# A change to a kernel

A Trainium2 kernel in raw Bass. Each change is traced through the code before it is run; then its result is given, and at the end why.

## The inputs

From the reference program:

~~~python
D_MODEL = 1024
BATCH = 1
SEQ = 256
DEPTH = 1
N_META = 16
BLOCK = 128
PAD_FRONT = BLOCK - N_META
N_HEADS = 8
QK_NOPE = 64
QK_ROPE = 32
V_DIM = 64
Q_LORA = 256
KV_LORA = 128
ROPE_THETA = 10000.0
ATTN_SCALE = (QK_NOPE + QK_ROPE) ** -0.5
ATTN_WIDTH = N_HEADS * V_DIM
CONV_DIM = 512
CONV_GROUPS = 8
CONV_W = 3
MIX_WIDTH = ATTN_WIDTH + CONV_DIM
IN_COLS = Q_LORA + KV_LORA + QK_ROPE + 3 * CONV_DIM
SPLITS = [Q_LORA, Q_LORA + KV_LORA, Q_LORA + KV_LORA + QK_ROPE,
          Q_LORA + KV_LORA + QK_ROPE + CONV_DIM, Q_LORA + KV_LORA + QK_ROPE + 2 * CONV_DIM]
N_GROUPS = 4
EXPERTS_PER_GROUP = 8
N_EXPERTS = N_GROUPS * EXPERTS_PER_GROUP
TOP_K = 2
D_FF = 256
EPS = 1e-6
NEG_INF = -1e30
CHUNK = 64
Q_BLOCK = 128
DA_HEADS = 4
DA_HEAD_DIM = 64
DA_V_DIM = 2 * DA_HEAD_DIM
DA_WIDTH = DA_HEADS * DA_V_DIM
ALIBI_MAX = 8.0
RET_HEADS = 4
RET_QK_DIM = 64
RET_V_DIM = 128
RET_WIDTH = RET_HEADS * RET_V_DIM
MIX_WIDTH_2 = DA_WIDTH + RET_WIDTH
DA_V_COLS = DA_WIDTH
def setup_inputs(seed=0):
    out = dict(first_inputs(seed))
    for name, value in second_inputs(seed + 1).items():
        if name != "x":
            out[name + "_2"] = value
    return out
def setup_inputs(seed=0):
    import zlib
    import numpy as np
    out = dict(_drawn_inputs(seed))
    spreads = {}
    factors = {'b_group_router': 3.972,
     'attn_norm_g_2': 2.908,
     'da_lambda_q2_2': 7.501,
     'da_lambda_k2_2': 5.629,
     'da_subln_g_2': 7.81,
     'ffn_norm_g_2': 3.974,
     'router_group_b_2': 8.0,
     'router_expert_b_2': 8.0,
     'final_norm_g_2': 8.045,
     'da_lambda_q1_2': 8.0}
    for name, (base, spread) in spreads.items():
        noise = np.random.default_rng([zlib.crc32(name.encode()), seed]).standard_normal(out[name].shape)
        drawn = base * np.exp(spread * noise) if base else spread * noise
        out[name] = __import__('jax').numpy.asarray(drawn.astype(out[name].dtype))
    for name, factor in factors.items():
        out[name] = (out[name] * factor).astype(out[name].dtype)
    return out
~~~

## The kernel

This version passes the check below. Parts that the changes do not touch are left out, as marked.

~~~python
from contextlib import ExitStack
import numpy as np
import concourse.bass as bass
from concourse import mybir
ALU = mybir.AluOpType
ACT = mybir.ActivationFunctionType
F32 = mybir.dt.float32
I32 = mybir.dt.int32
F32R = mybir.dt.float32r
AX = mybir.AxisListType.X
P = 128
D = 1024
KC = D // P
TOK = 256
TT = TOK // P
META = 16
COLS = META + TOK
# ... lines 18 to 20 left out
QK = NOPE + ROPE
QL, KVL = 256, 128
# ... lines 23 to 26 left out
DH = 4
# ... lines 28 to 30 left out
LN_GAMMA = [float(np.log1p(-np.exp2(-5.0 - h))) for h in range(DH)]
SLOPES = [float(np.exp2(-8.0 * (h + 1) / DH)) for h in range(DH)]
GROUPS, PER_GROUP, EXPERTS = 4, 8, 32
CAP = 64
SLOTS = 2 * TOK
PAIRS = EXPERTS // 2
MAX_ROUNDS = TOK // CAP
RING = 12
CH = 2048
def stream_of_phase_one(t):
# ... lines 41 to 47 left out
    block(w_in, ZC + CONV, ZC + 2 * CONV)
    out.append((t["w_uq"][0].rearrange("(p c) n -> p c n", c=2), (2, HEADS * QK)))
    out.append((t["w_ukv"][0].rearrange("p (c n) -> p c n", c=1), (1, HEADS * (NOPE + VD))))
    block(w_in, ZC + 2 * CONV, ZC + 3 * CONV)
# ... lines 52 to 60 stand in the diff
    w_out = t["w_out_2"][0].rearrange("(c p) n -> p c n", p=P)
    out = []
    for b in range(6):
        for k in range(0, KC, 4):
            out.append((w_in[:, k:k + 4, 512 * b:512 * b + 512], (4, 512)))
# ... lines 66 to 83 left out
def two_block_kernel(nc, t, out):
    ctx = ExitStack()
    with ctx:
# ... lines 87 to 108 left out
        def ev(name):
            name = SHARED[name][0] if name in SHARED else name
            if name not in events:
                events[name] = ctx.enter_context(nc.semaphore(name))
            return events[name]
        def nth(name, n):
            if (name, n) in LAST_CHUNK:
                return chunk_used, LAST_CHUNK[name, n]
            return ev(name), (SHARED[name][1] if name in SHARED else 0) + n
        ring = sb("ring", [P, RING, CH])
        h = sb("h", [P, TT, D])
        xs = sb("xs", [P, TT, D])
        xT = sb("xT", [P, KC, COLS])
        gain_row = sb("gain_row", [P, D])
        ident = sb("ident", [P, P])
        ones = sb("ones", [P, P])
        before = sb("before", [P, P])
# ... lines 126 to 132 left out
        iota = sb("iota", [P, CAP])
# ... lines 134 to 141 left out
        ps = ctx.enter_context(nc.psum_tensor("ps", [P, 8, 512], F32))
# ... lines 143 to 162 left out
        rstd = tiny(3)
# ... lines 164 to 166 left out
        fine_root = tiny(4)
        fine_r = tiny(2, 2)
# ... lines 169 to 174 left out
        lam_a = tiny(2)
        lam_b = tiny(2)
# ... lines 177 to 203 left out
        with nc.sbuf_tensor("work", [P, 17664], F32) as work:
            pass
        UNDER = 12288
# ... lines 207 to 216 left out
        mix = a(TT, D)
# ... lines 218 to 233 left out
        from_one_i = pr.rearrange("p a b c -> p (a b c)")[:, 0:SLOTS].bitcast(I32)
        m = carve(work)
        xgP = m(KC, SLOTS + CAP)
        xg2 = m(2, KC, P)
        sil = m(512)
# ... lines 239 to 244 stand in the diff
        routed = m(TT, EXPERTS)
        mask1 = m(TT, EXPERTS)
        mask2 = m(TT, EXPERTS)
# ... lines 248 to 260 stand in the diff
        onehot = exact(TT, SLOTS)
        y_high = exact(D, start=0)
        y_low = exact(D)
        scat = exact(TT, P)
        assert UNDER + parts.shape[1] <= 17664
# ... lines 266 to 281 left out
        landed = [ctx.enter_context(nc.semaphore(f"landed{s}")) for s in range(RING)]
        chunk_used = ev("chunk_used")
        phase_one = stream_of_phase_one(t)
# ... lines 285 to 290 left out
        TURN = {"m1": 1, "m2": 2}
        EARLIER = {"m1": 0, "m2": PAIRS}
        n = len(phase_one)
        for cfg, after in zip(moes, (phase_two, [])):
# ... lines 295 to 317 left out
        def _(sp):
            def load(n0, spec, turn, per_turn):
                src, shape = spec
                n_free = n0 - RING + 1
# ... lines 322 to 327 stand in the diff
            for j, spec in enumerate(phase_one):
                load(j, spec, 0, 0)
            for cfg, rest in zip(moes, (phase_two, [])):
                tag = cfg["tag"]
                for p0, turns in LOOPS:
                    if turns == 1:
# ... lines 334 to 340 stand in the diff
                            specs = pair_chunks(cfg["gate"], cfg["up"], cfg["down"], cfg["ff"], i * 2 + (p0 + k))
                            for j, spec in enumerate(specs):
                                load(cfg["base"] + (p0 + k) * cfg["per"] + j, spec, i, 2 * cfg["per"])
                sp.wait_ge(ev("rounds"), TURN[tag])
                extra, earlier_x = extra_rounds(sp, tag)
                with sp.If(extra > 0):
                    with sp.Fori(0, extra) as r:
                        with sp.Fori(0, PAIRS) as q:
                            specs = pair_chunks(cfg["gate"], cfg["up"], cfg["down"], cfg["ff"], q)
                            for j, (src, shape) in enumerate(specs):
                                if j % 2 == 0:
                                    sp.wait_ge(ev(f"{tag}_x_used"), (r * PAIRS + q) * cfg["per"] + j)
                                dst = spare[j % 2][:, 0:shape[0] * shape[1]].rearrange("p (a b) -> p a b", b=shape[1])
                                sp.dma_start(dst, src).then_inc(ev(f"{tag}_x_landed{j % 2}"), 16)
                for j, spec in enumerate(rest):
                    load(cfg["next"] + j, spec, 0, 0)
            for tt in range(TT):
                sp.wait_ge(ev("result"), tt + 1)
                sp.dma_start(out[0, tt * P:(tt + 1) * P, :], xs[:, tt, :]).then_inc(ev("stored"), 16)
            sp.wait_ge(ev("stored"), 16 * TT)
# ... lines 361 to 366 left out
        def _(pool):
            def keep_where(v, op, fill, base, pattern, mult):
                return pool.affine_select(out=v, in_=v, compare_op=op, fill=fill, base=base, pattern=pattern,
                                          channel_multiplier=mult)
            pool.memset(ident[:, :], 0.0).then_inc(ev("g0"), 1)
# ... lines 372 to 375 left out
            keep_where(ident[:, :], ALU.not_equal, 1.0, 0, [[-1, P]], 1).then_inc(ev("tables_ready"), 1)
            keep_where(before[:, :], ALU.is_ge, 0.0, -1, [[1, P]], -1).then_inc(ev("tables_ready"), 1)
            keep_where(mask, ALU.is_ge, NEG, META + P, [[-1, COLS]], 1).then_inc(ev("tables_ready"), 1)
            pool.iota(iota_i[:, :], pattern=[[1, CAP]], base=0, channel_multiplier=0).then_inc(ev("tables_ready"), 1)
            pool.iota(pos_i[:, 3:4], pattern=[[1, 1]], base=0, channel_multiplier=1).then_inc(ev("tables_ready"), 1)
            pool.iota(from_one_i, pattern=[[1, SLOTS]], base=1, channel_multiplier=0).then_inc(ev("tables_ready"), 1)
# ... lines 382 to 398 left out
            def squares_sum(src, dst, waits, tag, done):
                n = 0 if tag == "conv" else 2 * CC - 2
                for c in range(CC):
# ... lines 402 to 406 left out
                    if c:
                        add = pool.tensor_tensor(dst, dst, sq[:, 2, :], ALU.add)
                        if c == CC - 1:
                            add.then_inc(ev(done), 1)
                            pool.wait_ge(*nth(done, 1))
                        else:
                            add.then_inc(ev("sq_step"), 1)
# ... lines 414 to 434 stand in the diff
                return ev(f"{cfg['tag']}_x_used"), n * cfg["per"] + j
            return chunk_used, n * cfg["per"] + (cfg["base"] + j)
        def moe_scalar(act, cfg):
            tag, ff, per = cfg["tag"], cfg["ff"], cfg["per"]
            gates = KC * ff // CH * 2
# ... lines 440 to 446 left out
            def bring(pair, buf, done):
                for e in range(2):
                    act.activation(xg2[:, buf, :, CAP * e:CAP * e + CAP], xgP[:, :, window(2 * pair + e)], ACT.Copy)\
                        .then_inc(done, 1)
            def pair(n, m, sfx="", bring_next=None):
                if bring_next is not None:
# ... lines 453 to 458 stand in the diff
                act.wait_ge(*products_done(cfg, m, per, sfx))
# ... lines 460 to 466 stand in the diff
                act.wait_ge(ev("xgP_odd"), 4 * turn + 2 * half + 2)
                act.activation(xg2[:, 0, 4 * half:4 * half + 4, CAP:2 * CAP], xgP[:, 4 * half:4 * half + 4, second],
                               ACT.Copy).then_inc(ev("xg"), 1)
# ... lines 470 to 475 stand in the diff
                    for k in range(2):
                        pair(first + p0 + k, p0 + k, "", (p0 + k + 1, (k + 1) % 2) if p0 + k + 1 < PAIRS else None)
                else:
# ... lines 479 to 481 left out
            act.wait_ge(ev("rounds"), TURN[tag])
# ... lines 483 to 490 left out
            act.wait_ge(ev("experts_summed"), earlier_x * 2 + extra * PAIRS + TURN[tag])
        def moe_vector(dve, cfg, chain):
            tag, ff, per = cfg["tag"], cfg["ff"], cfg["per"]
# ... lines 494 to 506 left out
            def take_gathered(f):
                dve.wait_ge(ev("gathered"), KC * (TURN[tag] - 1) + f + 1)
                dve.tensor_scalar(xgP[:, f, 0:SLOTS], ps[:, 4 + f % 4, :], gk[:, cfg["gains"], f:f + 1], None, ALU.mult)\
                    .then_inc(ev("xgP_even"), 1)
            def hidden(n, m, sfx=""):
                dve.wait_ge(ev(f"sil{sfx}"), n + 1)
                dve.wait_ge(*products_done(cfg, m, ups, sfx))
                dve.tensor_tensor(hs[:, 0:ff], sil[:, 0:ff], ps[:, 5, 0:ff], ALU.mult).then_inc(ev(f"h{sfx}"), 1)
# ... lines 515 to 530 left out
            def one_pair(p, n):
                build_weighted(p, n)
                hidden(n, p)
                take_scatter(n)
# ... lines 535 to 540 stand in the diff
            one_pair(0, EARLIER[tag])
            with dve.Fori(1, PAIRS) as p:
                one_pair(p, p + EARLIER[tag])
            dve.wait_ge(ev("rounds"), TURN[tag])
            extra, earlier_x = extra_rounds(dve, tag)
            with dve.If(extra > 0):
                with dve.Fori(0, extra) as r:
                    dve.wait_ge(ev("experts_summed"), r * PAIRS + (earlier_x * 2 + TURN[tag]))
# ... lines 549 to 560 left out
            dve.wait_ge(ev("experts_summed"), earlier_x * 2 + extra * PAIRS + TURN[tag])
        def moe_tensor(pe, cfg):
            tag, ff, per = cfg["tag"], cfg["ff"], cfg["per"]
            fc = ff // P
            rows_ = CH // ff
            turn_ = TURN[tag] - 1
            def gather():
                for f in range(KC):
# ... lines 569 to 575 stand in the diff
                        for tt in range(TT):
                            mm = pe.matmul(ps[:, 4 + f % 4, :], v[:, tt, f::KC].bitcast(F32R),
                                           onehot[:, tt, :].bitcast(F32R), start=(k + tt == 0), stop=(k + tt == 2))
                    mm.then_inc(ev("gathered"), 1)
            def gates_and_ups(get, used, n, odd, first=False, sfx=""):
# ... lines 581 to 583 left out
                for which in range(2):
                    for k0 in range(0, KC, rows_):
# ... lines 586 to 589 left out
                        for k in range(rows_):
                            for e in range(2):
                                slots = xg2[:, odd, k0 + k, CAP * e:CAP * e + CAP]
                                if first and e == 0:
                                    slots = xgP[:, k0 + k, 0:CAP]
                                mm = pe.matmul(ps[CAP * e:CAP * e + CAP, 4 + which, 0:ff], slots, chunks[e][:, k, :],
                                               start=(k0 + k == 0), stop=(k0 + k == KC - 1), skip_group_check=True)
                                if k == rows_ - 1:
# ... lines 598 to 603 stand in the diff
                    tr = pe.transpose(ps[:, 6, c * P:(c + 1) * P], hs[:, c:ff:fc], ident[:, :])
                tr.then_inc(ev(f"hTp{sfx}"), 1)
            def turn_weights(n, sfx=""):
                pe.wait_ge(ev(f"wonehot{sfx}"), n + 1)
                for tt in range(TT):
                    tr = pe.transpose(ps[:, 7, tt * P:(tt + 1) * P], wonehot[:, tt, :], ident[:, :])
                tr.then_inc(ev(f"scatp{sfx}"), 1)
            def down(get, used, j, n, sfx=""):
                pe.wait_ge(ev(f"hT{sfx}"), n + 1)
# ... lines 613 to 636 left out
            def two_pairs(q, q_first, turn, first):
                def getter(odd):
                    n0 = cfg["base"] + (2 * q_first + odd) * per
                    def get(j, shape):
                        views = []
                        for e in range(2):
                            slot, lap = (n0 + j + e) % RING, (n0 + j + e) // RING
                            pe.wait_ge(landed[slot], turn * (16 * (2 * per // RING)) + 16 * (lap + 1))
# ... lines 645 to 647 left out
                for odd in range(2):
                    n = q * 2 + (EARLIER[tag] + odd)
                    first_pair = first and not odd
                    if not first_pair:
# ... lines 652 to 663 stand in the diff
            two_pairs(0, 0, 0, True)
            with pe.Fori(0, PAIRS // 2 - 2) as i:
                two_pairs(i + 1, 1, i, False)
            two_pairs(PAIRS // 2 - 1, PAIRS // 2 - 1, 0, False)
# ... lines 668 to 670 left out
            pe.wait_ge(ev("rounds"), TURN[tag])
            extra, earlier_x = extra_rounds(pe, tag)
            with pe.If(extra > 0):
                with pe.Fori(0, extra) as r:
                    with pe.Fori(0, PAIRS) as q:
                        n = earlier_x * 2 + (r * PAIRS + q)
                        used = ev(f"{tag}_x_used")
                        def get(j, shape):
                            turn = r * PAIRS + q
                            for e in range(2):
                                pe.wait_ge(ev(f"{tag}_x_landed{e}"), (turn * (per // 2) + (j // 2 + 1)) * 16)
# ... lines 682 to 690 left out
        def route(dve, tag, chain):
            A = lg[:, :, 0:GROUPS]
            E = lg[:, :, GROUPS:36]
            def over(v, n):
                return v.unsqueeze(2).broadcast_to([P, TT, n])
            def first_of(values, top, hit, ids, lowest, mask_out, n):
                chain(dve.tensor_tensor(hit, values, over(top, n), ALU.is_ge))
                chain(dve.scalar_tensor_tensor(hit, hit, -64.0, ids, ALU.mult, ALU.add))
                chain(dve.tensor_reduce(lowest, hit, AX, ALU.min))
                chain(dve.tensor_tensor(mask_out, hit, over(lowest, n), ALU.is_equal))
            ids4 = iota[:, 0:GROUPS].unsqueeze(1).broadcast_to([P, TT, GROUPS])
            ids32 = iota[:, 0:EXPERTS].unsqueeze(1).broadcast_to([P, TT, EXPERTS])
            chain(dve.memset(first_slot[:, 0:1], 0.0))
            dve.wait_ge(ev("router_pe"), 3 * TURN[tag] - 1)
            chain(dve.tensor_copy(lg, ps[:, 7, 0:72].rearrange("p (t e) -> p t e", t=TT)))
            chain(dve.tensor_reduce(r_gmax, A, AX, ALU.max))
            dve.tensor_tensor(r_gd, A, over(r_gmax, GROUPS), ALU.subtract).then_inc(ev("router_diff"), 1)
            first_of(A, r_gmax, r_geq, ids4, r_gi, r_gm, GROUPS)
            chain(dve.tensor_scalar(r_pen, r_gm, 1.0, 1e30, ALU.subtract, ALU.mult))
            def grouped(v):
                return v.rearrange("p t (g e) -> p t g e", g=GROUPS)
            def per_group(v):
                return v.unsqueeze(3).broadcast_to([P, TT, GROUPS, PER_GROUP])
            chain(dve.tensor_tensor(grouped(em), grouped(E), per_group(r_gm), ALU.mult))
            chain(dve.tensor_tensor(grouped(em), grouped(em), per_group(r_pen), ALU.add))
            chain(dve.tensor_reduce(r_m1, em, AX, ALU.max))
            first_of(em, r_m1, e_t, ids32, r_i1, mask1, EXPERTS)
            chain(dve.scalar_tensor_tensor(em, mask1, -2e30, em, ALU.mult, ALU.add))
            chain(dve.tensor_reduce(r_m2, em, AX, ALU.max))
            dve.tensor_tensor(r_dd, r_m2, r_m1, ALU.subtract).then_inc(ev("router_diff"), 1)
            first_of(em, r_m2, e_t, ids32, r_i2, mask2, EXPERTS)
            dve.tensor_tensor(routed, mask1, mask2, ALU.add).then_inc(ev("routed"), 1)
        def weigh_experts(dve, tag, chain):
            def over(v, n):
                return v.unsqueeze(2).broadcast_to([P, TT, n])
            dve.wait_ge(ev("router_exp"), 2 * TURN[tag] - 1)
            chain(dve.tensor_reduce(r_gsum, r_ge, AX, ALU.add))
            chain(dve.reciprocal(r_gw, r_gsum))
            dve.wait_ge(ev("router_exp"), 2 * TURN[tag])
            chain(dve.tensor_scalar(r_e1, r_e, 1.0, None, ALU.add))
            chain(dve.reciprocal(r_w1, r_e1))
            chain(dve.tensor_tensor(r_w1, r_w1, r_gw, ALU.mult))
            chain(dve.tensor_tensor(r_w2, r_w1, r_e, ALU.mult))
            chain(dve.tensor_tensor(comb, mask1, over(r_w1, EXPERTS), ALU.mult))
            chain(dve.tensor_tensor(e_t, mask2, over(r_w2, EXPERTS), ALU.mult))
            chain(dve.tensor_tensor(comb, comb, e_t, ALU.add))
        def place(dve, tag, chain):
            dve.wait_ge(ev("router_pe"), 3 * TURN[tag])
            pos = ps[:, 7, 128:192].rearrange("p (t e) -> p t e", t=TT)
            chain(dve.tensor_tensor_scan(first_slot[:, 1:EXPERTS + 1], ones[:, 0:EXPERTS], ps[:, 7, 192:224], 0.0,
                                         ALU.mult, ALU.add))
            first = first_slot[:, 0:EXPERTS].unsqueeze(1).broadcast_to([P, TT, EXPERTS])
            chain(dve.scalar_tensor_tensor(slot_of, pos, 1.0, first, ALU.add, ALU.add))
            chain(dve.tensor_tensor(slot_of, slot_of, routed, ALU.mult))
            for tt in range(TT):
                chain(dve.max(top8[:, tt, :], slot_of[:, tt, :]))
            for tt in range(TT):
                chain(dve.tensor_scalar(onehot[:, tt, :].bitcast(F32R), from_one[:, :], top8[:, tt, 0:1], None,
                                        ALU.is_equal))
                dve.scalar_tensor_tensor(onehot[:, tt, :].bitcast(F32R), from_one[:, :], top8[:, tt, 1:2],
                                         onehot[:, tt, :], ALU.is_equal, ALU.add).then_inc(ev("onehot"), 1)
# ... lines 752 to 761 stand in the diff
            chain(dve.tensor_reduce(rnd[:, 3:4], rnd[:, 0:3], AX, ALU.add))
            dve.tensor_copy(rounds_i[:, TURN[tag] - 1:TURN[tag]], rnd[:, 3:4]).then_inc(ev("rounds"), 1)
        def route_scalar(act, tag):
            act.wait_ge(ev("router_pe"), 3 * TURN[tag] - 2)
            act.activation(lgT[0:36, :], ps[0:36, 6, 0:TOK], ACT.Identity, bias=br[:, :]).then_inc(ev("lgT"), 1)
            act.wait_ge(ev("router_diff"), 2 * TURN[tag] - 1)
            act.activation(r_ge, r_gd, ACT.Exp).then_inc(ev("router_exp"), 1)
            act.wait_ge(ev("router_diff"), 2 * TURN[tag])
            act.activation(r_e, r_dd, ACT.Exp).then_inc(ev("router_exp"), 1)
        def logits(pe, tag, tt):
            pe.wait_ge(ev("wr"), 32 * TURN[tag])
# ... lines 773 to 775 left out
            if tt:
                mm.then_inc(ev("router_pe"), 1)
        def turn_logits(pe, tag):
            pe.wait_ge(ev("lgT"), TURN[tag])
            for tt in range(TT):
                tr = pe.transpose(ps[:, 7, 36 * tt:36 * tt + 36], lgT[0:36, tt * P:(tt + 1) * P], ident[0:36, 0:36])
            tr.then_inc(ev("router_pe"), 1)
        def positions_of(pe, tag):
            pe.wait_ge(ev("routed"), TURN[tag])
            r0, r1 = routed[:, 0, :], routed[:, 1, :]
            pe.matmul(ps[:, 7, 128:160], before[:, :], r0, start=True, stop=True)
            pe.matmul(ps[:, 7, 160:192], before[:, :], r1, start=True, stop=False)
            pe.matmul(ps[:, 7, 160:192], ones[:, :], r0, start=False, stop=True)
            pe.matmul(ps[:, 7, 192:224], ones[:, :], r0, start=True, stop=False)
            pe.matmul(ps[:, 7, 192:224], ones[:, :], r1, start=False, stop=True).then_inc(ev("router_pe"), 1)
# ... lines 791 to 797 left out
        TURN_BANKS = {"n1": (2, 3, 4, 5), "n2": (4, 5, 6, 7), "n3": (5, 6, 7, 0)}
        def mean_square(act, tag, tt, src, junk, wait, parts=P):
# ... lines 800 to 805 left out
        def one_over(dve, tag, tt, chain, parts=P):
            dve.wait_ge(ev("root"), nth_row(tag, tt))
            chain(dve.reciprocal(rstd[0:parts, tt:tt + 1], root[0:parts, tt:tt + 1]))
# ... lines 809 to 827 left out
        def turn_tokens(pe, tag, tt):
            pe.wait_ge(ev("xs_ready"), STAGES_XS[tag] + tt + 1)
            for k in range(KC):
                tr = pe.transpose(ps[:, TURN_BANKS[tag][2 * tt + k // 4], k % 4 * P:(k % 4 + 1) * P], xs[:, tt, k::KC],
# ... lines 832 to 834 left out
        def take_turned(dve, tag, g, tt):
            for b in range(2 - tt):
                dve.wait_ge(ev("turned"), STAGES_TURNED[tag] + 2 * tt + b + 1)
                dve.tensor_tensor(xT[:, 4 * b:4 * b + 4, META + tt * P:META + (tt + 1) * P],
                                  ps[:, TURN_BANKS[tag][2 * tt + b], :].rearrange("p (k t) -> p k t", k=4),
                                  gk[:, g, 4 * b:4 * b + 4].unsqueeze(2).broadcast_to([P, 4, P]), ALU.mult)\
                    .then_inc(ev("xT_vector"), 1)
        def take_last_turned(act, tag, g):
            act.wait_ge(ev("turned"), STAGES_TURNED[tag] + 4)
            for k in range(4, KC):
                act.activation(xT[:, k, META + P:COLS], ps[:, TURN_BANKS[tag][3], (k - 4) * P:(k - 3) * P], ACT.Copy,
                               scale=gk[:, g, k:k + 1]).then_inc(ev("xT_scalar"), 1)
# ... lines 847 to 857 left out
        def _(act):
# ... lines 859 to 890 left out
            act.activation(kT[NOPE:QK, :, :], ps[0:ROPE, 1, 0:COLS].unsqueeze(1).broadcast_to([ROPE, HEADS, COLS]),
                           ACT.Copy).then_inc(ev("kr_ready"), 1)
# ... lines 893 to 915 left out
            for g in range(4):
# ... lines 917 to 921 left out
                act.activation(u[:, g, 0:TOK], conv[:, g, :], ACT.Copy, scale=cols[:, 16 + g:17 + g])\
                    .then_inc(ev("convG_ready"), 1)
            act.wait_ge(ev("attnT_raw"), 2)
# ... lines 925 to 930 stand in the diff
            act.wait_ge(*nth("pcp", 2))
            for tt in range(TT):
                for half in range(2):
                    act.activation(mix[:, tt, 512 * half:512 * half + 512], ps[:, 2 + 2 * tt + half, :],
                                   ACT.Copy, scale=fine_r[:, 0, tt:tt + 1]).then_inc(ev("mixc"), 1)
            for tt in range(TT):
                mean_square(act, "o1", tt, mix[:, tt, :], xs[:, tt, :], (ev("mixa"), tt + 1))
                mean_square(act, "n1", tt, h[:, tt, :], xs[:, tt, :], nth("mixed1", tt + 1))
            act.wait_ge(ev("params_in"), 144)
            act.dma_start(gain_row[:, :], t["post_ffn_norm"].broadcast_to([P, D])).then_inc(ev("gain_row"), 16)
# ... lines 941 to 956 stand in the diff
            for tt in range(TT):
                mean_square(act, "o2", tt, ps[:, 2 * tt:2 * tt + 2, :], xs[:, tt, :].rearrange("p (a b) -> p a b", a=2),
                            (ev("experts_summed"), 1))
            for tt in range(TT):
                mean_square(act, "n2", tt, h[:, tt, :], xs[:, tt, :], nth("h_two", tt + 1))
            act.wait_ge(*nth("h_two", TT))
            act.dma_start(gain_row[:, :], t["final_norm_g_2"].rearrange("(a n) -> a n", a=1).broadcast_to([P, D]))\
                .then_inc(ev("gain_row"), 16)
            take_last_turned(act, "n2", 2)
            for c in range(DH):
                act.wait_ge(*nth("kdp", c + 1))
                act.activation(kdT[:, c, :], ps[:, 4 + c, 0:TOK], ACT.Copy).then_inc(ev("kd_ready"), 1)
            for tt in range(TT):
                act.wait_ge(*nth("vdp", tt + 1))
                act.activation(vda[:, tt, :], ps[:, tt, :], ACT.Copy).then_inc(ev("vd_ready"), 1)
# ... lines 972 to 977 left out
            for c in range(4):
                act.wait_ge(*nth("rp", c + 1))
                act.activation(rT[:, c, :], ps[:, c, 0:TOK], ACT.Copy).then_inc(ev("r_ready"), 1)
            exps2(1, sd1)
            for tt in range(TT):
                act.wait_ge(*nth("vrp", tt + 1))
                act.activation(vr[:, tt, :], ps[:, 4 + tt, :], ACT.Copy).then_inc(ev("vr_ready"), 1)
# ... lines 985 to 989 left out
            for tt in range(TT):
                for kind, bank in ((0, 1 + 2 * tt), (1, 2 + 2 * tt)):
# ... lines 992 to 998 left out
                    act.activation(hroot[:, tt, 4 * kind:4 * kind + 4], hss[:, tt, 4 * kind:4 * kind + 4], ACT.Sqrt,
                                   bias=eps).then_inc(ev("hroot"), 1)
# ... lines 1001 to 1020 left out
        def _(dve):
            count = [0]
            def chain(ins):
                count[0] += 1
                ins.then_inc(ev("vector_chain"), 1)
                dve.wait_ge(ev("vector_chain"), count[0])
# ... lines 1027 to 1033 left out
                dve.tensor_scalar(xs[:, tt, :], h[:, tt, :], rstd[:, tt:tt + 1], None, ALU.mult).then_inc(ev("xs_ready"), 1)
            one_over(dve, "n0", 2, chain, META)
            dve.tensor_scalar(metan, meta, rstd[0:META, 2:3], None, ALU.mult).then_inc(ev("xs_ready"), 1)
# ... lines 1037 to 1129 left out
            for g in range(4):
# ... lines 1131 to 1141 left out
                dve.tensor_copy(pT[0:META, 1 + tt, :, :] if tt == 0 else pT[0:META, 2, :, :],
                                ps[0:META, 2:6, COLS:COLS + P]).then_inc(ev("pT_ready"), 1)
                dve.wait_ge(*nth("gbp", g + 1))
                dve.tensor_tensor(conv[:, g, :], ps[:, 0, 0:TOK], conv[:, g, :], ALU.mult).then_inc(ev("conv_ready"), 1)
                if g % 2:
# ... lines 1147 to 1173 stand in the diff
            chain(dve.tensor_copy(decay[:, 0, P:TOK], dist[:, P:TOK]))
            chain(dve.scalar_tensor_tensor(dist[:, P:TOK], decay[:, 0, P:TOK], -1.0, decay[:, 0, P:TOK], ALU.mult, ALU.max))
            chain(dve.memset(dist[0:64, P + 64:TOK], 1e33))
            for hh in range(DH):
                chain(dve.tensor_scalar(bias[:, hh, :], dist, -SLOPES[hh], None, ALU.mult))
            dve.tensor_copy(rnd[:, 0:1], eps).then_inc(ev("dist_ready"), 1)
            dve.wait_ge(*nth("lag_i_ready", 1))
            dve.tensor_copy(dist, dist_i).then_inc(ev("lag_ready"), 1)
            dve.wait_ge(ev("lams_in"), 64)
            chain(dve.tensor_tensor(lams[:, 0:2, :], lams[:, 0:2, :], lams[:, 2:4, :], ALU.mult))
# ... lines 1184 to 1195 stand in the diff
                one_over(dve, "o2", tt, chain)
                chain(dve.scalar_tensor_tensor(xs[:, tt, :].rearrange("p (a b) -> p a b", a=2), ps[:, 2 * tt:2 * tt + 2, :],
                                               rstd[:, tt:tt + 1], gain_row[:, :].rearrange("p (a b) -> p a b", a=2),
                                               ALU.mult, ALU.mult))
                dve.tensor_tensor(h[:, tt, :], h[:, tt, :], xs[:, tt, :], ALU.add).then_inc(ev("h_two"), 1)
            for tt in range(TT):
                one_over(dve, "n2", tt, chain)
                dve.tensor_scalar(xs[:, tt, :], h[:, tt, :], rstd[:, tt:tt + 1], None, ALU.mult).then_inc(ev("xs_ready"), 1)
# ... lines 1204 to 1209 left out
            for mp in range(2):
                dve.scalar_tensor_tensor(sd0[:, 4 * mp:4 * mp + 4, :], ps[:, 2 + mp, :].rearrange("p (h k) -> p h k", h=DH),
                                         DD ** -0.5, bias[:, :, P:TOK], ALU.mult, ALU.add).then_inc(ev("biased0"), 1)
# ... lines 1213 to 1215 left out
            for mp in range(2):
                dve.scalar_tensor_tensor(sd1[:, 4 * mp:4 * mp + 4, :],
                                         ps[:, 4 + 2 * mp:6 + 2 * mp, :].rearrange("p a (h k) -> p (a h) k", h=2),
                                         DD ** -0.5, bias, ALU.mult, ALU.add).then_inc(ev("biased1"), 1)
# ... lines 1220 to 1261 left out
                dve.tensor_scalar(xs[:, tt, :], h[:, tt, :], rstd[:, tt:tt + 1], None, ALU.mult).then_inc(ev("xs_ready"), 1)
# ... lines 1263 to 1275 left out
        def _(pe):
            def chunk(n, spec):
                pe.wait_ge(landed[n % RING], 16 * (n // RING + 1))
                return chunk_view(n % RING, spec[1])
# ... lines 1280 to 1310 left out
            for c in range(2):
                for tt in range(TT):
                    tr = pe.transpose(ps[:, 7, c * TOK + tt * P:c * TOK + (tt + 1) * P], zq[:, tt, c:QL:2], ident[:, :])
# ... lines 1314 to 1351 left out
            for j, bank in enumerate((5, 2, 3, 4)):
# ... lines 1353 to 1355 left out
                for hh in range(4):
                    tr = pe.transpose(ps[0:QK, bank, hh * P:(hh + 1) * P], qs[:, tt, h0 + hh, :], ident[:, :])
# ... lines 1358 to 1370 left out
            def weigh_values(g):
# ... lines 1372 to 1378 left out
                for lo, n_, bank, _ in blocks:
                    for hh in range(4):
                        dst = ps[0:n_, 2 + hh, COLS:COLS + P] if bank is None else ps[0:n_, bank, hh * P:(hh + 1) * P]
                        tr = pe.transpose(dst, pr[:, g % 2, hh, lo:lo + n_], ident[:, :])
# ... lines 1383 to 1408 left out
            def project(n, lhs, out_bank, done, total, before_tile=None):
                for tt in range(TT):
                    if before_tile:
                        before_tile(tt)
                    for j in range(total // 2):
# ... lines 1414 to 1419 left out
                        if tt:
                            mm.then_inc(chunk_used, 1)
# ... lines 1422 to 1428 left out
            pe.wait_ge(ev("attnT_raw"), 2)
# ... lines 1430 to 1433 left out
            mm.then_inc(ev("fine_ms"), 1)
            pe.wait_ge(ev("attnG_ready"), 4)
            pe.wait_ge(ev("fine_root"), 1)
            project(12, gc, lambda tt, half: [6, 7, 0, 1][2 * tt + half], ev("pap"), 4)
            pe.wait_ge(ev("mixc"), 4)
            for tt in range(TT):
                turn_tokens(pe, "n1", tt)
# ... lines 1441 to 1469 stand in the diff
                turn_tokens(pe, "n2", tt)
            turned(pe, "n2", 1)
            base2 = moes[0]["next"]
            def by_token(n, banks, done, wait=None):
                if wait:
                    pe.wait_ge(*wait)
                for tt in range(TT):
                    for j in range(2):
# ... lines 1478 to 1481 left out
                        if tt:
                            mm.then_inc(chunk_used, 1)
# ... lines 1484 to 1505 left out
            for j in range(3):
                pe.wait_ge(ev("a_ready"), 1 + (j > 0))
                pe.wait_ge(*nth("r_ready", 4))
                for hh in range(DH):
                    src = sd0[:, hh, :] if j == 0 else sd1[:, hh, (j - 1) * P:j * P]
                    tr = pe.transpose(ps[:, j, hh * P:(hh + 1) * P], src, ident[:, :])
# ... lines 1512 to 1538 left out
            def turn_heads(tt):
                if tt:
                    pe.wait_ge(*nth("gr_ready", 2))
                for kind in range(2):
# ... lines 1543 to 1545 left out
                    for c in range(DH):
                        tr = pe.transpose(ps[:, 5 + j if j < 3 else 0, c * P:(c + 1) * P], src[:, tt, c * P:(c + 1) * P],
# ... lines 1548 to 1582 left out
~~~

## The check

Each version is built for the chip and then run in the instruction-level simulator with its race detector on. The run must end, and the outputs must be finite and agree with the reference within bounds. A version can fail by a data race, a semaphore race, a deadlock, NaN or inf, wrong values, a read of memory that it has not written, or a refusal by the build. The simulator fills memory that was never written with NaN and refuses most reads of bytes that still belong to an earlier tile.

## Change 1, to the kernel above

~~~diff
--- before.py
+++ after.py
@@ -52,9 +52,6 @@
     block(w_in, ZC, ZC + CONV)
     for c in (4, 6, 0, 2):
         out.append((w_out[:, c:c + 2, :], (2, D)))
-    for name in ("w_sh_gate", "w_sh_up"):
-        out.append((t[name][0].rearrange("(p c) n -> p c n", c=KC), (KC, 256)))
-    out.append((t["w_sh_down"][0].rearrange("(p c) n -> p c n", c=2), (2, D)))
     return out
 def stream_of_phase_two(t):
     w_in = t["w_in_2"][0].rearrange("(p c) n -> p c n", c=KC)
@@ -239,6 +236,8 @@
         hs = m(512)
         hT = m(4, P)
         y = m(D)
+        bias = m(DH, TOK, start=9344)
+        decay = m(DH, TOK)
         wonehot = m(TT, P)
         comb = m(TT, EXPERTS)
         posm = m(TT, EXPERTS)
@@ -248,13 +247,14 @@
         em = m(TT, EXPERTS)
         e_t = m(TT, EXPERTS)
         slot_of = m(TT, EXPERTS)
-        bias = m(DH, TOK)
-        decay = m(DH, TOK)
-        dist = m(TOK)
-        assert 4608 + 2048 + 1536 + 1024 + 256 + 8 * 64 + 2048 + 256 <= UNDER
+        assert 9344 + 2048 + 256 + 8 * 64 <= UNDER
         lg = m(TT, 36, start=KC * (SLOTS + CAP))
         lgT = m(TOK)
         dist_i = y[:, 0:TOK].bitcast(I32)
+        dist = y[:, TOK:2 * TOK]
+        shared_in = work[:, 512:512 + 2 * CH].rearrange("p (w k n) -> p w k n", w=2, k=KC)
+        shared_hs = y[:, 0:512].rearrange("p (t n) -> p t n", t=TT)
+        shared_hT = y[:, 512:1024].rearrange("p (j s) -> p j s", s=P)
         exact = carve(parts)
         xs_high = exact(TT, D)
         xs_low = exact(TT, D)
@@ -322,6 +322,17 @@
                 if not isinstance(turn, int) or n_free + turn * per_turn > 0:
                     sp.wait_ge(chunk_used, turn * per_turn + n_free)
                 sp.dma_start(chunk_view(n0 % RING, shape), src).then_inc(landed[n0 % RING], 16)
+            def load_shared(n):
+                if n == RING + 12:
+                    sp.wait_ge(ev("fine_ms"), 1)
+                    for w, name in enumerate(("w_sh_gate", "w_sh_up")):
+                        sp.dma_start(shared_in[:, w, :, :], t[name][0].rearrange("(p c) n -> p c n", c=KC))\
+                            .then_inc(ev("shared_in"), 16)
+            def load_shared_down():
+                sp.wait_ge(ev("router_pe"), 1)
+                sp.wait_ge(ev("xs_low"), TT)
+                sp.dma_start(xs[:, :, :], t["w_sh_down"][0].rearrange("(p c) n -> p c n", c=2))\
+                    .then_inc(ev("shared_down_in"), 16)
             for tt in range(TT):
                 sp.dma_start(h[:, tt, :], t["x"][0, tt * P:(tt + 1) * P, :]).then_inc(ev(f"x_in{tt}"), 16)
             sp.dma_start(meta, t["meta_tokens"][:, :]).then_inc(ev("meta_in"), 16)
@@ -334,7 +345,11 @@
                         for k in range(2):
                             specs = pair_chunks(cfg["gate"], cfg["up"], cfg["down"], cfg["ff"], p0 + k)
                             for j, spec in enumerate(specs):
+                                if tag == "m1":
+                                    load_shared(cfg["base"] + (p0 + k) * cfg["per"] + j)
                                 load(cfg["base"] + (p0 + k) * cfg["per"] + j, spec, 0, 0)
+                        if tag == "m1" and p0 == 0:
+                            load_shared_down()
                         continue
                     with sp.Fori(0, turns) as i:
                         for k in range(2):
@@ -414,21 +429,21 @@
                             n += 1
                             pool.wait_ge(ev("sq_step"), n)
             squares_sum(conv, sq[:, 0, :], [(ev("conv_ready"), c + 1) for c in range(CC)], "conv", "conv_sq_ready")
+            pool.wait_ge(ev("attnT_raw"), TT)
+            pool.iota(dist_i, pattern=[[-1, TOK]], base=P, channel_multiplier=1).then_inc(ev("dist_i_ready"), 1)
             squares_sum(attnT, sq[:, 1, :], [(ev("attnT_raw"), TT)] * CC, "attn", "attn_sq_ready")
+            pool.wait_ge(ev("dist_ready"), 1)
+            pool.iota(dist_i, pattern=[[1, TOK]], base=0, channel_multiplier=-1).then_inc(ev("lag_i_ready"), 1)
+            pool.wait_ge(ev("decay_raw"), DH)
+            keep_where(decay, ALU.is_ge, 0.0, 0, [[0, DH], [1, TOK]], -1).then_inc(ev("decay_ready"), 1)
             def split_tokens(tag):
                 for tt in range(TT):
-                    pool.wait_ge(ev("xs_ready"), {"m1": 4, "m2": 8}[tag] + tt)
+                    pool.wait_ge(ev("xs_ready"), {"m1": 5, "m2": 9}[tag])
                     pool.tensor_copy(xs_high[:, tt, :].bitcast(F32R), xs[:, tt, :]).then_inc(ev("xs_high"), 1)
                     pool.wait_ge(ev("xs_high"), 2 * TURN[tag] - 1 + tt)
                     pool.tensor_tensor(xs_low[:, tt, :].bitcast(F32R), xs[:, tt, :], xs_high[:, tt, :], ALU.subtract)\
                         .then_inc(ev("xs_low"), 1)
-            pool.wait_ge(*nth("mixed1", TT))
-            pool.iota(dist_i, pattern=[[-1, TOK]], base=P, channel_multiplier=1).then_inc(ev("dist_i_ready"), 1)
             split_tokens("m1")
-            pool.wait_ge(ev("dist_ready"), 1)
-            pool.iota(dist_i, pattern=[[1, TOK]], base=0, channel_multiplier=-1).then_inc(ev("lag_i_ready"), 1)
-            pool.wait_ge(ev("decay_raw"), DH)
-            keep_where(decay, ALU.is_ge, 0.0, 0, [[0, DH], [1, TOK]], -1).then_inc(ev("decay_ready"), 1)
             split_tokens("m2")
         def products_done(cfg, n, j, sfx=""):
             if sfx:
@@ -453,6 +468,10 @@
                     bring(*bring_next, ev("xg"))
                 act.wait_ge(*products_done(cfg, m, gates, sfx))
                 act.activation(sil[:, 0:ff], ps[:, 4, 0:ff], ACT.Silu).then_inc(ev(f"sil{sfx}"), 1)
+                if tag == "m1" and isinstance(n, int) and n == 0:
+                    act.wait_ge(ev("sh_hTp"), 1)
+                    act.activation(shared_hT, ps[:, 7, :].rearrange("p (j s) -> p j s", s=P), ACT.Copy)\
+                        .then_inc(ev("sh_hT"), 1)
                 act.wait_ge(ev(f"hTp{sfx}"), n + 1)
                 act.activation(hT[:, 0:ff // P, :], ps[:, 6, 0:ff].rearrange("p (c s) -> p c s", s=P), ACT.Copy)\
                     .then_inc(ev(f"hT{sfx}"), 1)
@@ -460,7 +479,7 @@
                 act.activation(y[:, 512:1024], ps[:, 7, :], ACT.Copy, scale=slot_weight).then_inc(ev(f"y1{sfx}"), 1)
             take_gathered(1)
             take_gathered(3)
-            act.wait_ge(ev("placed"), 5 * TURN[tag])
+            act.wait_ge(ev("placed"), 5 * TURN[tag] - 1)
             second = window(1)
             for half in range(2):
                 act.wait_ge(ev("xgP_even"), 4 * turn + 2 * half + 2)
@@ -470,6 +489,7 @@
                 if half == 0:
                     take_gathered(5)
                     take_gathered(7)
+            act.wait_ge(ev("placed"), 5 * TURN[tag])
             first = EARLIER[tag]
             for p0, turns in LOOPS:
                 if turns == 1:
@@ -535,6 +555,8 @@
                 take_y(n)
             for f in range(0, KC, 2):
                 take_gathered(f)
+                if f == 0:
+                    dve.memset(xgP[:, :, SLOTS:SLOTS + CAP], 0.0).then_inc(ev("placed"), 1)
             if tag == "m2":
                 weigh_experts(dve, tag, chain)
             count_rounds(dve, tag, chain)
@@ -569,7 +591,7 @@
                     if f == 0:
                         pe.wait_ge(ev("onehot"), TT * TURN[tag])
                     if f == 3:
-                        pe.wait_ge(ev("placed"), 5 * TURN[tag])
+                        pe.wait_ge(ev("placed"), 5 * TURN[tag] - 1)
                     if f >= 4:
                         pe.wait_ge(ev("xgP_odd" if f % 2 else "xgP_even"), 4 * turn_ + (f - 4) // 2 + 1)
                     for k, v in enumerate((xs_high, xs_low)):
@@ -598,6 +620,20 @@
                                     mm.then_inc(used, 1)
                         j += 2
                 return j
+            def turn_shared():
+                for tt in range(TT):
+                    for c in range(2):
+                        tr = pe.transpose(ps[:, 7, (2 * tt + c) * P:(2 * tt + c + 1) * P], shared_hs[:, tt, c::2],
+                                          ident[:, :])
+                tr.then_inc(ev("sh_hTp"), 1)
+            def shared_down():
+                pe.wait_ge(ev("shared_down_in"), 16)
+                for tt in range(TT):
+                    for half in range(2):
+                        for c in range(2):
+                            pe.matmul(ps[:, 2 * tt + half, :], shared_hT[:, 2 * tt + c, :],
+                                      xs[:, c, 512 * half:512 * half + 512],
+                                      start=(c == 0), stop=False, skip_group_check=True)
             def turn_hidden(n, sfx=""):
                 pe.wait_ge(ev(f"h{sfx}"), n + 1)
                 for c in range(fc):
@@ -652,12 +688,19 @@
                         done = q * 2 + (EARLIER[tag] + odd - 1)
                     opens = tag == "m2" and first and odd
                     j = gates_and_ups(getter(odd), chunk_used, n, odd, first_pair)
+                    shared = tag == "m1" and first_pair
+                    if shared:
+                        turn_shared()
                     if not first_pair:
                         scatter(done, 0, opens, False)
                     turn_hidden(n)
                     if not first_pair:
                         scatter(done, 1, opens, False)
+                    if shared:
+                        pe.wait_ge(ev("sh_hT"), 1)
                     turn_weights(n)
+                    if shared:
+                        shared_down()
                     down(getter(odd), chunk_used, j, n)
             pe.wait_ge(ev("xs_low"), TT * TURN[tag])
             gather()
@@ -752,10 +795,9 @@
             chain(dve.scalar_tensor_tensor(posm, pos, 1.0, routed, ALU.add, ALU.mult))
             dve.tensor_reduce(r_c, ps[:, 7, 192:224], AX, ALU.max).then_inc(ev("placed"), 1)
             dve.tensor_copy(starts_i[:, :], first_slot[:, 0:EXPERTS]).then_inc(ev("placed"), 1)
-            dve.memset(xgP[:, :, SLOTS:SLOTS + CAP], 0.0).then_inc(ev("placed"), 1)
             dve.tensor_scalar(posm, posm, -1.0, None, ALU.add).then_inc(ev("placed"), 1)
             dve.tensor_copy(slot_no[:, :], iota[:, :]).then_inc(ev("placed"), 1)
-            dve.wait_ge(ev("placed"), 5 * TURN[tag])
+            dve.wait_ge(ev("placed"), 5 * TURN[tag] - 1)
         def count_rounds(dve, tag, chain):
             for k in range(1, MAX_ROUNDS):
                 chain(dve.tensor_scalar(rnd[:, k - 1:k], r_c, float(CAP * k), None, ALU.is_gt))
@@ -925,6 +967,11 @@
             for c in range(CC):
                 act.activation(gc[:, c, 0:TOK], attnT[:, c, :], ACT.Copy, scale=cols[:, 12 + c:13 + c])\
                     .then_inc(ev("attnG_ready"), 1)
+            act.wait_ge(ev("lag_ready"), 1)
+            for hh in range(DH):
+                act.activation(decay[:, hh, :], dist, ACT.Exp, scale=LN_GAMMA[hh]).then_inc(ev("decay_raw"), 1)
+            act.wait_ge(ev("lam_a"), 1)
+            act.activation(lam_b, lam_a, ACT.Exp).then_inc(ev("lam_b"), 1)
             act.wait_ge(ev("fine_ms"), 1)
             act.activation(fine_root, ps[:, 1, 0:4], ACT.Sqrt, bias=eps).then_inc(ev("fine_root"), 1)
             act.wait_ge(ev("fine_r"), 1)
@@ -941,16 +988,9 @@
             take_last_turned(act, "n1", 1)
             act.wait_ge(ev("br"), 32)
             route_scalar(act, "m1")
-            act.wait_ge(ev("lag_ready"), 1)
-            for hh in range(DH):
-                act.activation(decay[:, hh, :], dist, ACT.Exp, scale=LN_GAMMA[hh]).then_inc(ev("decay_raw"), 1)
-            act.wait_ge(ev("lam_a"), 1)
-            act.activation(lam_b, lam_a, ACT.Exp).then_inc(ev("lam_b"), 1)
-            for tt in range(TT):
-                act.wait_ge(chunk_used, 16)
+            for tt in range(TT):
+                act.wait_ge(ev("sh_gates"), tt + 1)
                 act.activation(sil[:, 256 * tt:256 * tt + 256], ps[:, 4 + tt, 0:256], ACT.Silu).then_inc(ev("sh_sil"), 1)
-            act.wait_ge(ev("sh_hTp"), 1)
-            act.activation(hT, ps[:, 6, :].rearrange("p (c s) -> p c s", s=P), ACT.Copy).then_inc(ev("sh_hT"), 1)
             act.wait_ge(ev("router_pe"), 1)
             load_router(act, "router_group_w_2", "router_group_b_2", "router_expert_w_2", "router_expert_b_2")
             moe_scalar(act, moes[0])
@@ -1147,27 +1187,6 @@
                     dve.wait_ge(ev("atp"), tt + 1)
                     dve.tensor_copy(attnT[:, :, tt * P:(tt + 1) * P], ps[:, 1, :].rearrange("p (c t) -> p c t", c=4))\
                         .then_inc(ev("attnT_raw"), 1)
-            dve.wait_ge(ev("fine_root"), 1)
-            dve.reciprocal(fine_r.rearrange("p a b -> p (a b)"), fine_root).then_inc(ev("fine_r"), 1)
-            dve.wait_ge(ev("fine_r"), 1)
-            dve.wait_ge(ev("mixc"), 4)
-            dve.wait_ge(ev("gain_row"), 16)
-            for tt in range(TT):
-                dve.wait_ge(*nth("pap", tt + 1))
-                part = mix[:, tt, :].rearrange("p (a b) -> p a b", a=2)
-                dve.scalar_tensor_tensor(part, ps[:, (6, 0)[tt]:(8, 2)[tt], :], fine_r[:, 1, tt:tt + 1], part,
-                                         ALU.mult, ALU.add).then_inc(ev("mixa"), 1)
-                if tt:
-                    take_turned(dve, "n1", 1, 0)
-                one_over(dve, "o1", tt, chain)
-                chain(dve.scalar_tensor_tensor(mix[:, tt, :], mix[:, tt, :], rstd[:, tt:tt + 1], gain_row[:, :],
-                                               ALU.mult, ALU.mult))
-                dve.tensor_tensor(h[:, tt, :], h[:, tt, :], mix[:, tt, :], ALU.add).then_inc(ev("mixed1"), 1)
-                one_over(dve, "n1", tt, chain)
-                dve.tensor_scalar(xs[:, tt, :], h[:, tt, :], rstd[:, tt:tt + 1], None, ALU.mult).then_inc(ev("xs_ready"), 1)
-            take_turned(dve, "n1", 1, 1)
-            route(dve, "m1", chain)
-            weigh_experts(dve, "m1", chain)
             dve.wait_ge(*nth("dist_i_ready", 1))
             chain(dve.tensor_copy(dist, dist_i))
             chain(dve.tensor_scalar(decay[:, 0, 0:P], dist[:, 0:P], 1.0, None, ALU.mult))
@@ -1184,12 +1203,33 @@
             dve.tensor_reduce(lam_a, lams[:, 0:2, :], AX, ALU.add).then_inc(ev("lam_a"), 1)
             dve.wait_ge(ev("lam_b"), 1)
             chain(dve.scalar_tensor_tensor(lam, lam_b[:, 0:1], LAMBDA_INIT, lam_b[:, 1:2], ALU.add, ALU.subtract))
+            dve.wait_ge(ev("fine_root"), 1)
+            dve.reciprocal(fine_r.rearrange("p a b -> p (a b)"), fine_root).then_inc(ev("fine_r"), 1)
+            dve.wait_ge(ev("fine_r"), 1)
+            dve.wait_ge(ev("mixc"), 4)
+            dve.wait_ge(ev("gain_row"), 16)
+            for tt in range(TT):
+                dve.wait_ge(*nth("pap", tt + 1))
+                part = mix[:, tt, :].rearrange("p (a b) -> p a b", a=2)
+                dve.scalar_tensor_tensor(part, ps[:, (6, 0)[tt]:(8, 2)[tt], :], fine_r[:, 1, tt:tt + 1], part,
+                                         ALU.mult, ALU.add).then_inc(ev("mixa"), 1)
+                if tt:
+                    take_turned(dve, "n1", 1, 0)
+                one_over(dve, "o1", tt, chain)
+                chain(dve.scalar_tensor_tensor(mix[:, tt, :], mix[:, tt, :], rstd[:, tt:tt + 1], gain_row[:, :],
+                                               ALU.mult, ALU.mult))
+                dve.tensor_tensor(h[:, tt, :], h[:, tt, :], mix[:, tt, :], ALU.add).then_inc(ev("mixed1"), 1)
+                one_over(dve, "n1", tt, chain)
+                dve.tensor_scalar(xs[:, tt, :], h[:, tt, :], rstd[:, tt:tt + 1], None, ALU.mult).then_inc(ev("xs_ready"), 1)
+            take_turned(dve, "n1", 1, 1)
+            route(dve, "m1", chain)
+            weigh_experts(dve, "m1", chain)
             for tt in range(TT):
                 dve.wait_ge(ev("sh_sil"), tt + 1)
-                dve.wait_ge(chunk_used, 16)
-                dve.tensor_tensor(hs[:, 256 * tt:256 * tt + 256], sil[:, 256 * tt:256 * tt + 256],
+                dve.tensor_tensor(shared_hs[:, tt, :], sil[:, 256 * tt:256 * tt + 256],
                                   ps[:, 4 + tt, 256:512], ALU.mult).then_inc(ev("sh_h"), 1)
-            place(dve, "m1", chain)
+                if tt == 0:
+                    place(dve, "m1", chain)
             moe_vector(dve, moes[0], chain)
             dve.wait_ge(ev("gain_row"), 32)
             for tt in range(TT):
@@ -1441,29 +1481,17 @@
                 turned(pe, "n1", tt)
                 logits(pe, "m1", tt)
             turn_logits(pe, "m1")
-            for which in range(2):
-                w = chunk(14 + which, phase_one[14 + which])
-                for tt in range(TT):
+            pe.wait_ge(ev("shared_in"), 32)
+            for tt in range(TT):
+                for which in range(2):
                     for k in range(KC):
                         mm = pe.matmul(ps[:, 4 + tt, 256 * which:256 * which + 256],
-                                       xT[:, k, META + tt * P:META + (tt + 1) * P], w[:, k, :],
+                                       xT[:, k, META + tt * P:META + (tt + 1) * P], shared_in[:, which, k, :],
                                        start=(k == 0), stop=(k == KC - 1))
-                mm.then_inc(chunk_used, 1)
-            positions_of(pe, "m1")
+                mm.then_inc(ev("sh_gates"), 1)
+                if tt == 0:
+                    positions_of(pe, "m1")
             pe.wait_ge(ev("sh_h"), 2)
-            for tt in range(TT):
-                for c in range(2):
-                    tr = pe.transpose(ps[:, 6, (2 * tt + c) * P:(2 * tt + c + 1) * P],
-                                      hs[:, 256 * tt + c:256 * tt + 256:2], ident[:, :])
-            tr.then_inc(ev("sh_hTp"), 1)
-            w = chunk(16, phase_one[16])
-            pe.wait_ge(ev("sh_hT"), 1)
-            for tt in range(TT):
-                for half in range(2):
-                    for c in range(2):
-                        mm = pe.matmul(ps[:, 2 * tt + half, :], hT[:, 2 * tt + c, :], w[:, c, 512 * half:512 * half + 512],
-                                       start=(c == 0), stop=False, skip_group_check=True)
-            mm.then_inc(chunk_used, 1)
             moe_tensor(pe, moes[0])
             pe.wait_ge(*nth("h_two", 2))
             for tt in range(TT):
~~~

### Trace

1. Hunks in order.
 - Stream: drops three shared-expert chunks.
 - Carve: moves `bias`, `decay`, `dist`; adds `shared_in`, `shared_hs`, `shared_hT`.
 - SP: `load_shared` and `load_shared_down` fill `shared_in` and `xs`.
 - Pool: iotas and the decay mask move early; `split_tokens` waits 5 and 9.
 - Scalar: `shared_hT` copy in pair 0, `placed` waits change, decay exps move early.
 - Vector: tail memset goes behind `take_gathered(0)`; distance block moves early; `place` sits inside the shared loop.
 - Tensor: `turn_shared` (bank 7) and `shared_down` (banks 0 to 3) move into pair 0; `sh_gates` replaces `chunk_used`.

2. Layout. `xgP` is 8*576 = 4608 columns, `xg2` ends at 6656, `sil` 7168, `hs` 7680, `hT` 8192, `y` 9216. `bias` takes 9344 to 10368 and `decay` 10368 to 11392. `wonehot` ends at 11648 and eight 64-column tables end at 12160, below 12288. `shared_in` is 512 to 4608, inside `xgP` and clear of `lg` at 4608. `shared_hs` is 8192 to 8704 and `shared_hT` 8704 to 9216. Within the m carve the new areas overlap only `xgP` and `y`, as intended. The attention-time carves ahead of `mix`, which fix its offset, and the second-phase carves are left out, so their overlap with `shared_in`, `bias` and `decay` cannot be settled.

3. Ring counts. Three chunks leave the stream (14, 15, 16), and three `chunk_used` increments leave the PE: two in the `which` loop and one after the down product. The base becomes 14. A pair has two gate, two up and two down chunks, per = 6; 2*6/12 is one lap, so the `landed` formula holds. `products_done` uses `cfg["base"]`, and `base2` uses `next`. The body of `LAST_CHUNK` is left out.

4. Does `load_shared` fire once? The static trips k = 0, 1 cover n = 14 to 25; `RING + 12` is 24, met once. Load 23 waits `chunk_used` 12 and load 24 waits 13. PE issues `fine_ms` before `project(12, ...)`, so SP's wait on `fine_ms` needs no later load. Both DMAs give 32, exactly what PE awaits.

5. Can `load_shared_down` stall the machine? It follows load 25 (`chunk_used` 14, met by the end of project 12). Then it needs `router_pe` 1 and `xs_low` 2. The logits need no ring chunk, and Pool needs only `xs_ready` 5. Pair 0 uses chunks 14 to 19, already issued. No cycle appears.

6. Is `xs` free for that DMA? Readers are Pool's split (closed by `xs_low` 2) and PE's `turn_tokens` for both tiles (closed by `router_pe` 1, on the matmul after them; the Trainium skill's tensor page has matmuls complete in program order). `xs_ready` reaches 5 only after Vector's second n1 write: n0 gives 3, n1 gives 4 and 5. For m2, n2 gives 6, 7 and n3 gives 8, 9, so 9 is right. The next writer, the `o2` junk, waits `experts_summed`, after `shared_down`.

7. Early distance block. Pool waits `attnT_raw` 2, writes `dist_i`, finishes the attention squares, then waits `dist_ready`. Vector reaches `dist_ready` with only `dist_i_ready`, then waits `lag_i_ready`. Scalar finishes `gc`, waits `lag_ready`, writes four exps, waits `lam_a`, gives `lam_b`. Vector resumes and waits `fine_root`, which Scalar issues after `lam_b`. The chain has no back edge. No `lams_in` load sits in the code Scalar moved across.

8. Does `shared_hs` overwrite `dist` or `dist_i` under a reader? Scalar's `dist` reads precede its `lam_b`, awaited by Vector. Pool's second iota is closed by `lag_i_ready`, and `dist_i` is last read by Vector's copy carrying `lag_ready`. `decay` is masked by Pool after `decay_raw` 4. Closed.

9. Shared gates. PE fills bank 4, signals `sh_gates` 1, runs `positions_of` (needs `routed`, issued in `route` earlier on Vector), then fills bank 5. Scalar reads bank 4 on `sh_gates` 1; Vector reads bank 4 after `sh_sil` 1, then `place` reads bank 7 on `router_pe` 3. Scalar may read bank 5 meanwhile, a different bank. `sh_h` 2 holds PE before gather rewrites banks 4 and 5, and before pair 0's Silu rewrites `sil`.

10. `placed`. `r_c`, `starts_i`, `posm`, `slot_no` give 1 to 4; the memset gives 5. For m2, 5*2-1 = 9 is 5+4. All increments are Vector's, and that queue is FIFO. PE's f = 3 wait at 4 protects the bank 7 reads of `posm` and `r_c`. Vector reaches the memset after `gathered` 1, which needs no fifth increment, so no deadlock. The memset overwrites `shared_in` bytes, but PE reached gather after the gate matmuls.

11. Could Scalar read the unwritten tail before `placed` 5? It copies only `window(1)`, starting at expert 0's count, at most 256 tokens, ending by 320, below 512. Gathers write 0:512. The `bring` calls come after the wait at 5. PE's pair 0 reads 0:64.

12. Bank 7 in pair 0. `turn_shared` follows `gates_and_ups`, whose second-expert operands come from `xg`; Scalar issues the second half's copies after `take_gathered(7)` has emptied bank 7. The lines waiting on `xg` are left out, but those operands are read before the transposes. Scalar copies on `sh_hTp`; PE waits `sh_hT` before `turn_weights` writes bank 7. `turn_hidden` uses bank 6 meanwhile. Scalar takes `sh_hTp` before `hTp`, matching PE's order.

13. `shared_hT` is read by `shared_down`, ahead of `down`, so the later `y` writes follow it. Index 2*tt+c pairs transposed column 2p+c with `w_sh_down` row 2p+c in `xs[:, c, :]`. Banks 0 to 3 open with start=(c == 0), and pair 0's scatter comes in pair 1 with `opens` false for m1. Sums add correctly.

14. The printed waits close every new access. The riskiest is the DMA of down weights into `xs`, closed by `sp.wait_ge(ev("xs_low"), TT)` together with `router_pe` 1. The remaining doubt is data race through the hidden carve under `shared_in` or `bias`. A pass is the forecast.

Verdict before the run: it passes the check (chance of passing: 75 in 100).

### Result

The version passed the check. It also gave the right result on a Trainium2 chip.

## Why change 1 passed

A near version failed with a data race:

~~~text
RaceCondition: Single-core race (core 0)
WRITE(xs) without proper synchronization with prior op READ(xs) which is PE instruction #339, but this WRITE is only synchronized with PE instructions through #330. The current op is SDMA packets on HWDGE queue of SP (qSPDynamicHW) engines 0,1,2,3,4,5,6,7,8,9,10,11,12,13,14,15 (#31 on engine 0).
Prior Instruction I-3277 :  PE Matmult wait:S[xs_ready]>=5 out=[dt.float32@ps_set+2048:[[4096, 128], [1, 128]]] in=[dt.float32@ident_set:[[128, 128], [1, 128]], dt.float32@xs_set+1024:[[2048, 128], [8, 128]]] start_tensor_calc=True stop_tensor_calc=True is_transpose=True tile_size=(128, 128) tile_position=(0, 0) 
[cut]
~~~

From that version to this one:

~~~diff
--- before.py
+++ after.py
@@ -330,4 +330,5 @@
                             .then_inc(ev("shared_in"), 16)
             def load_shared_down():
+                sp.wait_ge(ev("router_pe"), 1)
                 sp.wait_ge(ev("xs_low"), TT)
                 sp.dma_start(xs[:, :, :], t["w_sh_down"][0].rearrange("(p c) n -> p c n", c=2))\
~~~

The shared down weights are now loaded by DMA straight into `xs`, which still holds the normalised tokens that Pool's `split_tokens("m1")` and PE's `turn_tokens(pe, "n1", tt)` read. `sp.wait_ge(ev("xs_low"), TT)` does not cover PE's transposes of tile 1: Pool raises `xs_low` after `xs_ready` 5, and PE's transposes of tile 1 start on that same `xs_ready` 5, so neither orders the other.

The near version has only that wait. Its message names the pair: the SP queue's WRITE(xs) against PE instruction #339, with PE known done only through #330. I-3277 waits `xs_ready` at 5, reads from `xs_set+1024` (tile 1, k = 0) and writes `ps_set+2048`, bank 4, which is `TURN_BANKS["n1"][2]`.

This version adds `sp.wait_ge(ev("router_pe"), 1)`. That first increment is attached to the final logits matmul of tile 1, issued after all of both tiles' transposes. The rule that a later matmul's completion covers earlier ones comes from the Trainium skill's tensor page: matmuls complete in program order. That a DMA overwriting read bytes must be ordered after each reader comes from the message.

The trace in hindsight. The forecast was right. Step 6 decided it: it listed both readers of `xs` and closed each with its own wait; the near run shows that the `router_pe` wait is necessary.

Step 5 has one false detail: "Pool needs only `xs_ready` 5". Before `split_tokens("m1")` Pool's queue also waits for `attnT_raw`, `dist_ready` and `decay_raw` 4. Step 7 supplies the `attnT_raw` and `dist_ready` waits and the exps behind `decay_raw`, so no cycle follows.

Steps 2, 3 and 12 rested partly on left-out lines: the earlier carves under `shared_in` and `bias`, the `LAST_CHUNK` table, and the waits on `xg`. The pass settles those for the simulator, and the correct chip result agrees.

To carry over. When a DMA reuses a buffer that several engines read after one shared "ready" semaphore, list every reader and require that a wait covers the completion of each. Where neither engine orders the other, one reader's finish says nothing about another that started on the same count.
